# A change to a kernel

A Trainium2 kernel in raw Bass. Each change is traced through the code before it is run; then its result is given, and at the end why.

## The inputs

From the reference program:

~~~python
D_MODEL = 1024
BATCH = 1
SEQ = 512
DEPTH = 2
HEAD_DIM = 64
ROPE_THETA = 10000.0
NORM_EPS = 1e-6
BLOCK = 128
A_HEADS = 6
IDX_HEADS = 8
IDX_DIM = 64
TOPK_MAX = 256
B_GROUPS = ((128, 1), (512, 4), (2048, 16))
B_HEADS_PER_GROUP = 4
B_HEADS = B_HEADS_PER_GROUP * len(B_GROUPS)
C_HEADS = 8
C_KV_HEADS = 2
C_WINDOW = 128
N_BRANCHES = 3
D_FF = 4 * D_MODEL
IN_WIDTHS = (A_HEADS * HEAD_DIM, HEAD_DIM, HEAD_DIM,
             IDX_HEADS * IDX_DIM, IDX_DIM, IDX_HEADS,
             B_HEADS * HEAD_DIM, B_HEADS * HEAD_DIM, B_HEADS * HEAD_DIM,
             C_HEADS * HEAD_DIM, C_KV_HEADS * HEAD_DIM, C_KV_HEADS * HEAD_DIM,
             N_BRANCHES * D_MODEL)
IN_WIDTH = sum(IN_WIDTHS)
SB_HEADS = 4
MLA_HEADS = 4
RWKV_HEADS = 8
SB_WIDTH = SB_HEADS * HEAD_DIM
MLA_WIDTH = MLA_HEADS * HEAD_DIM
RWKV_WIDTH = RWKV_HEADS * HEAD_DIM
MIX_WIDTH = SB_WIDTH + MLA_WIDTH + RWKV_WIDTH
MLA_Q_LORA = 192
MLA_KV_LORA = 128
MLA_NOPE_DIM = 64
MLA_ROPE_DIM = 32
def setup_inputs(seed=0):
    out = dict(first_inputs(seed))
    for name, value in second_inputs(seed + 1).items():
        if name != "x":
            out[name + "_2"] = value
    return out
def setup_inputs(seed=0):
    import zlib
    import numpy as np
    out = dict(_drawn_inputs(seed))
    spreads = {}
    factors = {'idx_k_norm': 3.262,
     'sinks': 8.0,
     'mla_q_norm_2': 8.0,
     'mla_kv_norm_2': 8.0,
     'rwkv_w2_2': 3.809,
     'rwkv_a0_2': 6.695,
     'rwkv_gn_g_2': 8.0,
     'rwkv_gn_b_2': 8.0,
     'ffn_conv_b_2': 8.0}
    for name, (base, spread) in spreads.items():
        noise = np.random.default_rng([zlib.crc32(name.encode()), seed]).standard_normal(out[name].shape)
        drawn = base * np.exp(spread * noise) if base else spread * noise
        out[name] = __import__('jax').numpy.asarray(drawn.astype(out[name].dtype))
    for name, factor in factors.items():
        out[name] = (out[name] * factor).astype(out[name].dtype)
    return out
~~~

## The kernel

This version passes the check below. Parts that the changes do not touch are left out, as marked.

~~~python
from contextlib import ExitStack
import numpy as np
import concourse.bass as bass
from concourse import mybir
F32 = mybir.dt.float32
F32R = mybir.dt.float32r
I32 = mybir.dt.int32
ALU = mybir.AluOpType
ACT = mybir.ActivationFunctionType
AX_X = mybir.AxisListType.X
P = 128
L = 512
# ... lines 13 to 16 left out
HD = 64
A_HEADS, IDX_HEADS, B_GROUP_HEADS, C_HEADS = 6, 8, 4, 8
# ... lines 19 to 21 left out
NEG = -1.0e30
# ... lines 23 to 47 left out
QW = NOPE + RD
PAIRS, CH = 4, 64
NCH = L // CH
# ... lines 51 to 64 left out
(C2_CAUSAL, C2_SBKEEP, C2_SBNEG, C2_TRI, C2_RW, C2_ND, C2_NO, C2_NDT, C2_I4, C2_RESET, C2_COS, C2_SIN) = (
    514, 1026, 1154, 1282, 1410, 1922, 2050, 2178, 2690, 3202, 3714, 4226)
# ... lines 67 to 70 left out
    def up(self, instruction, by=1):
        instruction.then_inc(self.sem, by)
        self.n += by
        return self.sem, self.base + self.n
class Banks:
    def __init__(self, start=0):
        self.fills, self.at, self.next = [start] * 8, {}, 0
    def plan(self, name):
        b = self.next
        self.next = (b + 1) % 8
        self.fills[b] += 1
        self.at[name] = (b, self.fills[b], 0)
    def plan_body(self, names, times):
        at = []
        before = list(self.fills)
# ... lines 86 to 94 left out
def build(nc, d, debug=False, stop=None):
    ctx = ExitStack()
    with ctx:
# ... lines 98 to 109 left out
        cst = place("cst", 4096, 4800)
# ... lines 111 to 113 left out
        ps = ctx.enter_context(nc.psum_tensor("ps", [P, 8, L], F32))
        full = [sem(f"bank{b}_full") for b in range(8)]
        read = [sem(f"bank{b}_read") for b in range(8)]
# ... lines 117 to 122 left out
        S = {n: sem(n) for n in (
            "rope_arg", "rope_sin", "squared", "root", "normed", "swapped", "roped", "ik_squared", "ik_normed",
            "relued", "iscored", "mask_ready", "row_min", "exped", "den_ready", "scaled", "sink_exped", "pt_kept", "o_kept",
            "gate_kept", "gated", "merged_ready", "h_ready", "hidden_kept", "slab_used",
# ... lines 127 to 133 stand in the diff
            nc.gpsimd.sem_clear(range(nums[0], nums[-1] + 1))
            nc.all_engine_barrier()
        ident = cst[:, C1_ID:C1_ID + P]
        ones = cst[:, C1_ONE:C1_ONE + P]
        blk = cst[:, C1_BLK:C1_BLK + P]
        causal = cst[:, C1_CAUSAL:C1_CAUSAL + P]
# ... lines 140 to 152 left out
        def weight_room(tag, at, raws, width=2048):
# ... lines 154 to 157 left out
        with nc.Block() as block:
            @block.sync
            def _(sy):
                for c in range(DC):
                    sy.dma_start(h[:, c, :], d["x"][c]).then_inc(loaded, 16)
                sy.dma_start(cst[:, 0:N_C1], d["cst1"]).then_inc(loaded, 16)
                sy.dma_start(swp[:, 0, :].bitcast(I32), d["pos"]).then_inc(loaded, 16)
            @block.vector
            def _(dve):
# ... lines 167 to 176 left out
                for dst, quarter in ((sin, 0.0), (cos, 0.25)):
# ... lines 178 to 192 left out
                    nc.vector.tensor_scalar(dst, dst, -3.1415925, None, ALU.max).then_inc(S["rope_arg"], 1)
                dve.wait_ge(S["rope_sin"], 2)
                nc.vector.tensor_scalar(sin, sin, cst[:, C1_SIGN:C1_SIGN + 1], None, ALU.mult).then_inc(dve_own, 1)
            @block.scalar
            def _(act):
                for n, dst in enumerate((sin, cos)):
                    act.wait_ge(S["rope_arg"], n + 1)
                    nc.scalar.activation(dst, dst, ACT.Sin).then_inc(S["rope_sin"], 1)
        close_block()
        def bank_to_fill(pe, jobs, name, it=None):
            b, n, per = jobs.at[name]
            if per:
                pe.wait_ge(read[b], it * per + (n - 1))
            elif n > 1:
                pe.wait_ge(read[b], n - 1)
            return b
        def bank_filled(eng, jobs, name, it=None):
            b, n, per = jobs.at[name]
            eng.wait_ge(full[b], it * per + n if per else n)
            return b
        def read_of(jobs, name, it=None):
            b, n, per = jobs.at[name]
            return read[b], (it * per + n if per else n)
# ... lines 216 to 231 left out
        def norm_apply(dve, jobs, name, gain, own, roots, r, x, dst=None):
            b = bank_filled(dve, jobs, name)
            nc.vector.tensor_scalar(r, ps[:, b, :], 1.0 / D, 1e-6, ALU.mult, ALU.add).then_inc(read[b], 1)
# ... lines 235 to 242 left out
        def split_u_hi(act, x):
            for c in range(DC):
                act.wait_ge(S["normed"], c + 1)
                nc.scalar.activation(u_hi[:, c, :], x[:, c % 4, :], ACT.Copy).then_inc(S["u_hi"], 1)
# ... lines 247 to 251 left out
        def split_w_hi(act, W, k, count, width=2048):
            raw, hi, lo = W
            nc.scalar.activation(hi[:, k % 2, 0:width], raw[:, k % raw.shape[1], 0:width], ACT.Copy).then_inc(S["w_hi"], 1)
        def split_w_lo(dve, W, k, count, width=2048):
            raw, hi, lo = W
            dve.wait_ge(S["w_hi"], count)
            nc.vector.tensor_tensor(lo[:, k % 2, 0:width], raw[:, k % raw.shape[1], 0:width],
                                    hi[:, k % 2, 0:width].bitcast(F32), ALU.subtract).then_inc(S["w_lo"], 1)
# ... lines 260 to 263 left out
        def dense_tile(pe, jobs, name, W, k, half, first_wait=None, it=None, x=None, first=0):
# ... lines 265 to 268 left out
            for c in range(DC):
                if first_wait is not None:
                    pe.wait_ge(first_wait, c + 1 + first)
# ... lines 272 to 274 left out
        with nc.Fori(0, DEPTH) as layer:
# ... lines 276 to 296 left out
            with nc.Block() as block:
# ... lines 298 to 331 left out
                def _(act, jobs=jobs):
# ... lines 333 to 337 left out
                    def swap(i, src):
# ... lines 339 to 342 left out
                        for q in range(4):
                            o = q ^ 1
                            nc.scalar.activation(swp[32 * q:32 * q + 32, i % 2, :], src[32 * o:32 * o + 32, :],
                                                 ACT.Copy).then_inc(S["swapped"], 1)
# ... lines 347 to 359 left out
                    for s in range(N_V1):
                        for tb in range(TB):
# ... lines 362 to 365 left out
                            else:
                                nc.scalar.activation(av[:, tb, :], ps[:, b, 0:HD], ACT.Copy)
                                nc.scalar.activation(cv[:, tb, :], ps[:, b, HD:3 * HD], ACT.Copy)
                                nc.scalar.activation(iw[:, tb, :], ps[:, b, 3 * HD:3 * HD + IDX_HEADS], ACT.Copy,
                                                     scale=IDX_HEADS ** -0.5).then_inc(read[b], 1)
# ... lines 371 to 441 left out
            with nc.Block() as block:
# ... lines 443 to 508 left out
                def _(act, jobs=jobs):
                    i = 0
                    for b in range(1, TB):
                        for hd in range(IDX_HEADS):
# ... lines 513 to 515 left out
                            nc.scalar.activation(rel[:, i % 2, 0:(b + 1) * P], ps[:, bank, 0:(b + 1) * P], ACT.Relu,
                                                 scale=HD ** -0.5).then_inc(read[bank], 1)
# ... lines 518 to 557 left out
                def _(dve, jobs=jobs):
# ... lines 559 to 594 left out
                    for s0, s1, s2, s3, s4 in steps():
                        if s0 is not None:
# ... lines 597 to 614 left out
                            first = mn if br == "A" else part[:, 0:1]
                            t = nc.vector.tensor_tensor_reduce(out=sc[:, k % 4, 0:w0], in0=ps[:, bank, 0:w0], in1=mask,
                                                               scale=-(HD ** -0.5), scalar=-NEG, op0=ALU.add, op1=ALU.min,
# ... lines 618 to 806 left out
                            dense_tile(pe, jobs, ("up", t), WF, t // 2, t % 2, it=hf)
# ... lines 808 to 883 left out
        jobs = Banks()
# ... lines 885 to 903 left out
        rr, rk, rv = (rw_in[:, PAIRS * i:PAIRS * (i + 1), :] for i in range(3))
# ... lines 905 to 925 left out
        with nc.Fori(0, DEPTH) as layer:
# ... lines 927 to 931 left out
            with nc.Block() as block:
# ... lines 933 to 963 left out
                def _(act, jobs=jobs):
# ... lines 965 to 976 left out
                    for t in range(N_T2):
                        b = bank_filled(act, jobs, ("t", t))
                        if t < T2_RW:
                            dst = [sbqk[:, 0, :], sbqk[:, 1, :], sbqk[:, 2, :], sbqk[:, 3, :], cq[:, 0, :], cq[:, 1, :],
# ... lines 981 to 1046 left out
            with nc.Block() as block:
                @block.tensor
                def _(pe, jobs=jobs):
# ... lines 1050 to 1072 left out
                    for m, s in steps2():
# ... lines 1074 to 1079 left out
                        if s[1] is not None:
# ... lines 1081 to 1083 left out
                            for c in range(TB):
                                b = bank_to_fill(pe, jobs, ("later", hd, c))
                                for c2 in range(c, TB):
                                    i = nc.tensor.matmul(ps[:, b, (c2 - c) * P:L - c * P],
                                                         cst[:, C2_TRI:C2_TRI + P] if c2 == c else ones,
                                                         x[:, ZO[c2]:ZO[c2 + 1]], start=(c2 == c), stop=(c2 == TB - 1),
                                                         skip_group_check=True)
                                i.then_inc(full[b], 1)
                        if s[2] is not None:
# ... lines 1093 to 1095 left out
                            for c in range(TB):
                                i = nc.tensor.matmul(ps[half(hd), b, c * P:L], sbv[:, c, hd * HD:(hd + 1) * HD],
                                                     zs[hd % 2][:, ZO[c]:ZO[c + 1]], start=(c == 0), stop=(c == TB - 1),
                                                     skip_group_check=True)
# ... lines 1100 to 1132 left out
                def _(act, jobs=jobs):
# ... lines 1134 to 1139 left out
                    for hd in range(MLA_HEADS):
                        b = bank_filled(act, jobs, ("q", hd))
                        nc.scalar.activation(mq[0:QW, hd, :], ps[0:QW, b, :], ACT.Copy).then_inc(read[b], 1)
                        b = bank_filled(act, jobs, ("k", hd))
                        nc.scalar.activation(mk[0:HD, hd, :], ps[0:HD, b, :], ACT.Copy).then_inc(read[b], 1)
                    for tb in range(TB):
                        b = bank_filled(act, jobs, ("mv", tb))
                        nc.scalar.activation(mv[:, tb, :], ps[:, b, 0:256], ACT.Copy).then_inc(read[b], 1)
                    own = Signal(act_own)
                    for m, s in steps2():
                        if s[0] is not None:
# ... lines 1151 to 1155 left out
                            act.wait_ge(*own.up(nc.scalar.activation(x, x, ACT.Exp, scale=-1.0)))
# ... lines 1157 to 1166 left out
                        if m[1] is not None:
# ... lines 1168 to 1170 left out
                            nc.scalar.activation(sc2[:, k % 4, 0:w], sc2[:, k % 4, 0:w], ACT.Exp, bias=small[:, k % 4:k % 4 + 1],
                                                 scale=-1.0, accum_out=small[:, 4 + k % 4:5 + k % 4]).then_inc(S["exped"], 1)
                        if m[2] is not None:
# ... lines 1174 to 1179 left out
                            nc.scalar.activation(pt2[:, k % 2, 0:w], ps[:, b, 0:w], ACT.Copy).then_inc(read[b], 1)
                        if m[3] is not None:
# ... lines 1182 to 1184 left out
                            nc.scalar.activation(o2_hi[half(hd), 2 + hd // 2, tb * P:(tb + 1) * P], ps[half(hd), b, 0:P],
                                                 ACT.Copy).then_inc(S["o_kept"], 1)
# ... lines 1187 to 1213 left out
                def _(dve, jobs=jobs):
# ... lines 1215 to 1218 left out
                    for i, (name, n) in enumerate((("cq_sum", Q_LORA), ("ckv_sum", P))):
                        b = bank_filled(dve, jobs, name)
                        nc.vector.tensor_scalar(mrs[:, i, :], ps[:, b, :], 1.0 / n, 1e-6, ALU.mult, ALU.add).then_inc(read[b], 1)
# ... lines 1222 to 1230 left out
                    nc.vector.tensor_tensor(kr, kr, krs[64:96, :], ALU.add).then_inc(S["kr_ready"], 1)
                    for hd in range(MLA_HEADS):
                        b = bank_filled(dve, jobs, ("qs", hd))
                        tmp = msq[64:96, hd % 2, :]
# ... lines 1235 to 1238 left out
                        nc.vector.tensor_tensor(tmp, ps[64:96, b, :], sn, ALU.mult).then_inc(read[b], 1)
# ... lines 1240 to 1243 left out
                        nc.vector.tensor_tensor(x, x, tmp, ALU.add).then_inc(S["q_ready"], 1)
                    for m, s in steps2():
# ... lines 1246 to 1254 left out
                        if m[0] is not None:
# ... lines 1256 to 1261 left out
                            nc.vector.tensor_tensor_reduce(out=sc2[:, k % 4, 0:w], in0=ps[:, b, 0:w],
                                                           in1=cst[:, C2_CAUSAL + L - w:C2_CAUSAL + L],
                                                           scale=-(QW ** -0.5), scalar=-NEG, op0=ALU.add, op1=ALU.min,
# ... lines 1265 to 1270 left out
                        if s[1] is not None:
                            hd = s[1]
                            for c in range(TB):
                                b = bank_filled(dve, jobs, ("later", hd, c))
                                x = zs[hd % 2][:, ZO[c]:ZO[c + 1]]
                                nc.vector.tensor_tensor(x, x, ps[:, b, 0:L - c * P], ALU.subtract).then_inc(read[b], 1)
# ... lines 1277 to 1281 left out
                        if s[2] is not None:
# ... lines 1283 to 1286 left out
                            nc.vector.tensor_tensor(o2_lo[half(hd), hd // 2, :], ps[half(hd), b, :],
                                                    o2_hi[half(hd), hd // 2, :].bitcast(F32), ALU.subtract).then_inc(read[b], 1)
                        if m[3] is not None:
# ... lines 1290 to 1294 left out
                            x = (half(hd), 2 + hd // 2, slice(tb * P, (tb + 1) * P))
                            nc.vector.tensor_tensor(o2_lo[x], ps[half(hd), b, 0:P], o2_hi[x].bitcast(F32), ALU.subtract)\
                              .then_inc(read[b], 1)
            close_block()
            alpha, beta = place("alpha", 17352, PAIRS, L)[:, :, :], place("beta", 19400, PAIRS, L)[:, :, :]
# ... lines 1300 to 1302 left out
            both = lambda name, at0, at1, *shape: [place(f"{name}{i}", at, *shape) for i, at in enumerate((at0, at1))]
            xs = both("xs", IN2, 21448, PAIRS, 2 * P)
            x3 = both("x3", IN2 + 1024, 22472, 3, PAIRS * P)
            xt = both("xt", IN2 + 2560, 24008, PAIRS, 3 * P)
            m4 = both("m4", 25544, 27592, PAIRS, 4 * P)
            inv = [place(f"inv{i}", 29640 + 512 * i, L)[:, :] for i in range(2)]
            state, rbuf, xbuf = (place(n, 30664 + 512 * i, L)[:, :] for i, n in enumerate(("state", "rbuf", "xbuf")))
# ... lines 1310 to 1318 stand in the diff
            SOLVE = [
                [("p2", "ndt", "nd", "act"), ("p2t", "nd", "ndt", "dve")],
                [("ip4", "p2t", "p2", "plus"), ("wt", "ip2", "q1", "act")],
                [("et", "ip4", "wt", "dve"), ("e", "wt", "ip4", "act")],
                [("m", "et", "no", "act"), ("mt", "no", "et", "dve")],
                [("m2", "mt", "m", "act"), ("m2t", "m", "mt", "dve")],
                [("im4", "m2t", "m2", "plus"), ("f1", "im2", "q2", "act")],
                [("ft", "im4", "f1", "act")],
# ... lines 1327 to 1333 stand in the diff
                    jobs.plan((name, p))
# ... lines 1335 to 1359 stand in the diff
                    pe.wait_ge(*read_of(jobs, (x, c)))
            def chain_pe(pe, jobs, c, what):
                q = c % 2
                b = bank_to_fill(pe, jobs, (what, c))
                if what == "r":
                    pe.wait_ge(S["state_ready"], c + 1)
                    pe.wait_ge(*read_of(jobs, ("first", c, PAIRS - 1)))
                    pe.wait_ge(*read_of(jobs, ("second", c, PAIRS - 1)))
                    pe.wait_ge(S["solved"], PAIRS * (c + 1))
                if what == "x":
                    pe.wait_ge(*read_of(jobs, ("inv", c)))
# ... lines 1371 to 1373 left out
                for p in range(PAIRS):
                    out = ps[:, b, p * P:(p + 1) * P]
                    bt, kt, vt = (xt[q][:, p, i * P:(i + 1) * P] for i in range(3))
                    al, rho = xs[q][:, p, 0:P], xs[q][:, p, P:2 * P]
                    mb, gt, mk2 = (m4[q][:, p, i * P:(i + 1) * P] for i in (1, 2, 3))
                    pairs = {"r": [(al, pr(state, p)), (gt, vt)],
                             "x": [(pr(inv[q], p), pr(rbuf, p))],
                             "t": [(bt, pr(xbuf, p)), (kt, vt)],
                             "y": [(pr(state, p), rho), (pr(xbuf, p), mb), (vt, mk2)]}[what]
                    for i, (lhs, rhs) in enumerate(pairs):
                        m = nc.tensor.matmul(out, lhs, rhs, start=(p == 0 and i == 0),
# ... lines 1385 to 1398 stand in the diff
                    sy.dma_start(lora, d["w2"][bass.ds(layer, 1), S2_LORA, :, 0:1024].rearrange("a p c -> p (a c)"))\
                      .then_inc(loaded, 16)
                    sy.wait_ge(loaded, 16)
                @block.tensor
                def _(pe, jobs=jobs):
                    pe.wait_ge(loaded, 16)
                    pe.wait_ge(S["lora_in"], 1)
                    for name, rows, src in (("w", slice(0, 64), wdad), ("a", slice(64, 128), wdad)):
                        for p in range(PAIRS):
                            b = bank_to_fill(pe, jobs, (name, p))
                            nc.tensor.matmul(ps[:, b, :], lora[rows, p * P:(p + 1) * P], src[rows, :], start=True, stop=True)\
                              .then_inc(full[b], 1)
                    for name, src, sig in (("kk", w4t, "kk_sq"), ("bonus", bonus, "first_masked")):
                        for p in range(PAIRS):
# ... lines 1413 to 1434 stand in the diff
                                    for x in (lhs, rhs):
# ... lines 1436 to 1446 stand in the diff
                            if sig is None:
                                pe.wait_ge(*read_of(jobs, ("y", NCH - 1)))
                            else:
                                pe.wait_ge(S[sig], p + 1)
                            nc.tensor.matmul(ps[:, b, :], blk, src[:, p, :], start=True, stop=True).then_inc(full[b], 1)
                    for p in range(PAIRS):
                        b = bank_to_fill(pe, jobs, ("g", p))
# ... lines 1454 to 1456 left out
                def _(act, jobs=jobs):
# ... lines 1458 to 1465 left out
                    for p in range(PAIRS):
                        nc.scalar.activation(w4t[:, p, :], rk[:, p, :], ACT.Square, scale=prm_col(P2_KK + p))\
# ... lines 1468 to 1471 left out
                    act.wait_ge(S["decayed"], PAIRS)
                    act.wait_ge(S["decayed"], PAIRS + 1)
                    nc.scalar.activation(w2t, w3t, ACT.Exp).then_inc(S["chunk_in"], 1)
# ... lines 1475 to 1492 stand in the diff
                                    b = bank_filled(act, jobs, (what, c - 1))
                                    nc.scalar.activation(rbuf if what == "r" else xbuf, ps[:, b, :], ACT.Copy,
# ... lines 1495 to 1504 stand in the diff
                    for p in range(PAIRS):
                        act.wait_ge(*read_of(jobs, ("var", p)))
                        nc.scalar.activation(w3t[:, p, :], w3t[:, p, :], ACT.Sqrt).then_inc(S["root"], 1)
                    for p in range(PAIRS):
                        act.wait_ge(*read_of(jobs, ("g", p)))
                        nc.scalar.activation(o2_hi[:, 4 + p, :], w1t[:, p, :], ACT.Copy).then_inc(S["o_kept"], 1)
                @block.gpsimd
                def _(pool, jobs=jobs):
# ... lines 1513 to 1540 stand in the diff
                    chain = lambda i: dve.wait_ge(*own.up(i))
                    for p in range(PAIRS):
                        b = bank_filled(dve, jobs, ("kk", p))
                        nc.vector.tensor_scalar(w6t[:, p, :], ps[:, b, :], 1e-12, None, ALU.max).then_inc(read[b], 1)
# ... lines 1545 to 1547 left out
                    for p in range(PAIRS):
                        nc.vector.tensor_tensor_scan(w3t[:, p, :], cst[:, C2_RESET:C2_RESET + L], w1t[:, p, :], 0.0,
                                                     ALU.mult, ALU.add).then_inc(S["decayed"], 1)
                    dve.wait_ge(S["decayed"], PAIRS)
                    nc.vector.tensor_tensor(w1t, w3t, w1t, ALU.subtract).then_inc(S["decayed"], 1)
                    dve.wait_ge(S["kk_root"], PAIRS)
                    chain(nc.vector.reciprocal(w6t, w6t))
                    for p in range(PAIRS):
                        i = own.up(nc.vector.scalar_tensor_tensor(alpha[:, p, :], rk[:, p, :], prm_col(P2_KK + p), w6t[:, p, :],
# ... lines 1557 to 1567 left out
                    for p in range(PAIRS):
                        nc.vector.scalar_tensor_tensor(bonus[:, p, :], rr[:, p, :], prm_col(P2_RK + p), rk[:, p, :],
# ... lines 1570 to 1572 left out
                    chain(nc.vector.tensor_copy(dend, w2t[:, :, CH - 1:L:CH]))
                    nc.vector.tensor_tensor(rr, rr, w2t, ALU.mult).then_inc(S["decayed"], 1)
                    dve.wait_ge(S["chunk_in"], 2)
                    chain(nc.vector.tensor_tensor(beta, beta, w3t, ALU.mult))
                    chain(nc.vector.tensor_tensor(rk, rk, w3t, ALU.mult))
                    dve.wait_ge(S["chunk_in"], 3)
                    chain(nc.vector.tensor_tensor(alpha, alpha, w1t, ALU.mult))
                    for p in range(PAIRS):
                        b = bank_filled(dve, jobs, ("bonus", p))
                        nc.vector.tensor_tensor(bonus[:, p, :], ps[:, b, :], rv[:, p, :], ALU.mult).then_inc(read[b], 1)
                    for p in range(PAIRS):
                        dve.wait_ge(*read_of(jobs, ("bonus", p)))
# ... lines 1585 to 1619 stand in the diff
                                b = bank_filled(dve, jobs, ("t", c - 1))
                                nc.vector.tensor_tensor(state, state, ps[:, b, :], ALU.add).then_inc(read[b], 1)
                                dve.wait_ge(*read_of(jobs, ("t", c - 1)))
# ... lines 1623 to 1628 stand in the diff
                          .then_inc(read[b], 1)
                    for p in range(PAIRS):
                        b = bank_filled(dve, jobs, ("var", p))
                        nc.vector.tensor_scalar(w3t[:, p, :], ps[:, b, :], 1.0 / HD, 64e-5, ALU.mult, ALU.add).then_inc(read[b], 1)
# ... lines 1633 to 1638 left out
                    for p in range(PAIRS):
                        i = own.up(nc.vector.scalar_tensor_tensor(w1t[:, p, :], w1t[:, p, :], prm_col(P2_GNB + p), bonus[:, p, :],
                                                                  ALU.add, ALU.add))
# ... lines 1642 to 1645 left out
                    for p in range(PAIRS):
                        dve.wait_ge(S["o_kept"], p + 1)
                        nc.vector.tensor_tensor(o2_lo[:, 4 + p, :], w1t[:, p, :], o2_hi[:, 4 + p, :].bitcast(F32), ALU.subtract)\
                          .then_inc(S["ln_out"], 1)
# ... lines 1650 to 1677 left out
            def ln_act(act, i):
# ... lines 1679 to 1683 left out
                for c in range(DC):
                    act.wait_ge(S["normed"], DC * i + c + 1)
                    g = (P2_LN1B, P2_LN2B)[i] + c
                    nc.scalar.activation(h[:, c, :], h[:, c, :], ACT.Identity, bias=prm_col(g)).then_inc(S["ln_out"], 1)
                    if i == 0 and c > 0:
                        act.wait_ge(S["ln_out"], c)
                        nc.scalar.activation(u_hi[:, c - 1, :], h[:, c - 1, :], ACT.Copy).then_inc(S["u_hi"], 1)
                if i == 0:
                    act.wait_ge(S["ln_out"], DC)
                    nc.scalar.activation(u_hi[:, DC - 1, :], h[:, DC - 1, :], ACT.Copy).then_inc(S["u_hi"], 1)
            def ln_dve(dve, i, own):
# ... lines 1695 to 1697 left out
                for c in range(DC):
                    nc.vector.tensor_tensor(h[:, c, :], h[:, c, :], nx, ALU.add).then_inc(S["centered"], 1)
                b = bank_filled(dve, jobs, f"var{i + 1}")
                nc.vector.tensor_scalar(nrm, ps[:, b, :], 1.0 / D, 1e-5, ALU.mult, ALU.add).then_inc(read[b], 1)
# ... lines 1702 to 1713 left out
            with nc.Block() as block:
# ... lines 1715 to 1744 left out
                            dense_tile(pe, jobs, ("up", j), W2, j, 1, it=it)
# ... lines 1746 to 1748 left out
                        dense_tile(pe, jobs, ("up", 4 + j), W2, j, 1)
# ... lines 1750 to 1773 left out
                def _(act, jobs=jobs):
# ... lines 1775 to 1782 left out
                    def pair(j, k, it, seq):
                        b = bank_filled(act, jobs, ("conv", j), it)
                        act.wait_ge(S["gelu"], seq + 1)
                        nc.scalar.activation(cv2, ps[:, b, :], ACT.Identity, bias=col(P2_CB, k),
                                             scale=col(P2_CW + 2 * FF2, k)).then_inc(S["mixed"], 1)
# ... lines 1788 to 1791 left out
                        nc.scalar.activation(at(hid2_hi, k), ge, ACT.Copy).then_inc(S["m_hi"], 1)
# ... lines 1793 to 1823 left out
                def _(dve, jobs=jobs):
# ... lines 1825 to 1836 left out
                    def pair(j, k, it, seq):
# ... lines 1838 to 1840 left out
                        nc.vector.scalar_tensor_tensor(x[:, 1:L], ps[:, b, 0:L - 1], col(P2_CW + FF2, k), x[:, 1:L],
                                                       ALU.mult, ALU.add).then_inc(dve_own, 1)
# ... lines 1843 to 1950 left out
def _second_constants():
# ... lines 1952 to 1966 left out
    c[:, C2_NDT:C2_NDT + 4 * P] = np.tile((a < b) & near, (1, 4))
# ... lines 1968 to 1997 left out
        for n, at in (("rwkv_mu", P2_MU), ("rwkv_w0", P2_W0), ("rwkv_a0", P2_A0), ("rwkv_k_k", P2_KK), ("rwkv_k_a", P2_KA),
                      ("rwkv_r_k", P2_RK), ("rwkv_gn_g", P2_GNG), ("rwkv_gn_b", P2_GNB), ("mla_kv_norm", P2_KVN),
                      ("ln1_g", P2_LN1G), ("ln1_b", P2_LN1B), ("ln2_g", P2_LN2G), ("ln2_b", P2_LN2B),
                      ("ffn_conv_w", P2_CW), ("ffn_conv_b", P2_CB)):
# ... lines 2002 to 2020 left out
~~~

## The check

Each version is built for the chip and then run in the instruction-level simulator with its race detector on. The run must end, and the outputs must be finite and agree with the reference within bounds. A version can fail by a data race, a semaphore race, a deadlock, NaN or inf, wrong values, a read of memory that it has not written, or a refusal by the build. The simulator fills memory that was never written with NaN and refuses most reads of bytes that still belong to an earlier tile. The race detector takes semaphore waits and drains, with what follows from them, as order. Queue order serves between TensorE's matmuls and transposes, except in the row-tile case below; on another engine it does not order a compute instruction's write after an earlier compute instruction's read, whatever the distance. It also counts as data races, when nothing orders them, two engines on one PSUM bank and 32-partition quadrant, reads included; two matmuls from different row tiles of one tiling mode into one bank and quadrant; and two Pool instructions in which different Q7 cores both read or both write the same 16 partitions, the cores being counted from each operand's start partition. A wait on an engine's compute instruction covers its earlier compute instructions. Most reads of SBUF or PSUM bytes last written under another tensor's name are refused, padding included.

## Change 1, to the kernel above

~~~diff
--- before.py
+++ after.py
@@ -127,7 +127,7 @@
             "mixed", "w_hi", "w_lo", "sq_used", "u_hi", "u_lo", "m_hi", "m_lo", "down_read", "relu_kept", "hid_sq", "prm_ready", "roots2", "mla_normed", "mla_squared", "kr_ready", "q_ready", "k_ready",
             "sb_abs", "sb_soft", "sb_masked", "sb_arg", "sb_weight", "centered", "shifted", "act_act", "gelu", "lora_in",
             "wa_ready", "kk_sq", "kk_root", "decayed", "chunk_in", "expanded", "first_masked", "sq_plus", "nd_ready",
-            "solved", "rv", "ln_out", "zeroed", "state_ready")}
+            "solved", "alpha_in", "rv", "ln_out", "zeroed", "state_ready")}
         def close_block():
             nums = [s.num for s in sems]
             assert nums == list(range(nums[0], nums[0] + len(nums)))
@@ -1310,9 +1310,12 @@
             dend = place("dend", 32200, PAIRS, NCH)[:, :, :]
             lora = place("lora", IN2 + 4096, 1024)[:, :]
             rs = place("rs", 32232, 16 * 512)[:, :]
-            names = ("nd", "no", "ndt", "q1", "p2", "ip2", "p2t", "ip4", "wt", "et", "e", "m", "mt", "q2", "m2", "m2t")
+            names = ("nd0", "no0", "ndt0", "q10", "nd1", "no1", "ndt1", "q11", "p2", "ip2", "p2t", "ip4", "wt", "et", "e", "mt")
             tmp = {n: rs[:, 512 * i:512 * (i + 1)] for i, n in enumerate(names)}
-            tmp.update(im2=tmp["p2"], im4=tmp["p2t"], f1=tmp["ip2"], ft=tmp["ip4"])
+            tmp.update(im2=tmp["p2"], im4=tmp["p2t"], f1=tmp["ip2"], ft=tmp["ip4"], m2=tmp["wt"], m2t=tmp["et"],
+                       m=tmp["p2t"], q2=tmp["ip4"])
+            def T(name, c):
+                return tmp[name + str(c % 2) if name in ("nd", "no", "ndt", "q1") else name]
             i4 = cst[:, C2_I4:C2_I4 + 512]
             def pr(x, p):
                 return x[:, p * P:(p + 1) * P]
@@ -1327,7 +1330,8 @@
                 [("inv", "e", "ft", "dve")],
             ]
             AFTER = {"p2": ("ip2", ALU.add), "mt": ("q2", ALU.subtract), "m2": ("im2", ALU.add)}
-            CHAIN = {1: "r", 2: "x", 3: "t", 4: "y"}
+            CHAIN = {0: "r", 1: "x", 2: "t", 3: "y"}
+            FRONT = {4: (0,), 5: (1,), 6: (2,), 7: (3,)}
             jobs = Banks()
             for name in ("w", "a"):
                 for p in range(PAIRS):
@@ -1335,25 +1339,28 @@
             for name in ("kk", "bonus"):
                 for p in range(PAIRS):
                     jobs.plan((name, p))
+            def plan_front(c, pairs):
+                for p in pairs:
+                    jobs.plan(("first", c, p))
+                    jobs.plan(("second", c, p))
+            plan_front(0, range(PAIRS))
             for c in range(NCH + 1):
-                if c < NCH:
-                    for p in range(PAIRS):
-                        jobs.plan(("first", c, p))
-                        jobs.plan(("second", c, p))
                 for s in range(len(SOLVE)):
                     if c < NCH:
                         for res, *_ in SOLVE[s]:
                             jobs.plan((res, c))
                     if c > 0 and s in CHAIN:
                         jobs.plan((CHAIN[s], c - 1))
+                    if c + 1 < NCH and s in FRONT:
+                        plan_front(c + 1, FRONT[s])
             for name in ("mean", "var", "g"):
                 for p in range(PAIRS):
                     jobs.plan((name, p))
             def wait_operand(pe, jobs, c, x):
-                if x in ("nd", "no"):
+                if x in ("nd", "no", "ndt"):
                     pe.wait_ge(*read_of(jobs, ("second", c, PAIRS - 1)))
-                elif x == "ndt" or x == "q1":
-                    pe.wait_ge(S["nd_ready"], 2 * c + (1 if x == "ndt" else 2))
+                elif x == "q1":
+                    pe.wait_ge(S["nd_ready"], c + 1)
                 elif x in ("ip2", "q2", "im2"):
                     pe.wait_ge(S["sq_plus"], 3 * c + ("ip2", "q2", "im2").index(x) + 1)
                 else:
@@ -1385,14 +1392,47 @@
                                              stop=(p == PAIRS - 1 and i == len(pairs) - 1), skip_group_check=True)
                 m.then_inc(full[b], 1)
             def expand(pool, c):
+                for i, src in enumerate((beta, rk, rv)):
+                    for hh in range(2):
+                        dst = x3[c % 2][:, i, :].rearrange("p (a b) -> p a b", b=P)[:, :, 64 * hh:64 * hh + 64]
+                        nc.gpsimd.tensor_scalar(dst, src[:, :, c * CH:(c + 1) * CH], cst[:, hh:hh + 1], None, ALU.mult)\
+                          .then_inc(S["expanded"], 1)
+            def expand_act(act, c):
+                for src, at in ((alpha, 0), (rr, P)):
+                    for hh in range(2):
+                        nc.scalar.activation(xs[c % 2][:, :, at + 64 * hh:at + 64 * hh + 64], src[:, :, c * CH:(c + 1) * CH],
+                                             ACT.Copy, scale=cst[:, hh:hh + 1]).then_inc(S["alpha_in"], 1)
+            def front_pe(pe, jobs, c, pairs):
+                pe.wait_ge(S["expanded"], 6 * (c + 1))
+                pe.wait_ge(S["alpha_in"], 4 * (c + 1))
                 q = c % 2
-                t = slice(c * CH, (c + 1) * CH)
-                blocks = [x3[q][:, i, :].rearrange("p (a b) -> p a b", b=P) for i in range(3)]
-                for src, dst, at in ((alpha, xs[q], 0), (rr, xs[q], P), (beta, blocks[0], 0), (rk, blocks[1], 0),
-                                     (rv, blocks[2], 0)):
-                    for hh in range(2):
-                        nc.gpsimd.tensor_scalar(dst[:, :, at + 64 * hh:at + 64 * hh + 64], src[:, :, t],
-                                                cst[:, hh:hh + 1], None, ALU.mult).then_inc(S["expanded"], 1)
+                for p in pairs:
+                    b = bank_to_fill(pe, jobs, ("first", c, p))
+                    bt, kt, vv = (pr(x3[q][:, i, :], p) for i in range(3))
+                    nc.tensor.matmul(ps[:, b, 0:256], bt, xs[q][:, p, :], start=True, stop=False, skip_group_check=True)
+                    nc.tensor.matmul(ps[:, b, 256:512], kt, xs[q][:, p, :], start=False, stop=True, skip_group_check=True)\
+                      .then_inc(full[b], 1)
+                    b = bank_to_fill(pe, jobs, ("second", c, p))
+                    for i, v in enumerate((bt, kt, vv)):
+                        nc.tensor.transpose(ps[:, b, i * P:(i + 1) * P], v, ident)
+                    nc.tensor.matmul(ps[:, b, 384:512], xs[q][:, p, 0:P], bt, start=True, stop=True,
+                                     skip_group_check=True).then_inc(full[b], 1)
+            def front_dve(dve, jobs, c, pairs, own):
+                for p in pairs:
+                    b = bank_filled(dve, jobs, ("first", c, p))
+                    own.up(nc.vector.tensor_tensor(pr(T("ndt", c), p), ps[:, b, 0:P], cst[:, C2_NDT:C2_NDT + P], ALU.mult))
+                    nc.vector.tensor_tensor(m4[c % 2][:, p, :], ps[:, b, :], cst[:, C2_RW:C2_RW + 512], ALU.mult)\
+                      .then_inc(read[b], 1)
+                    b = bank_filled(dve, jobs, ("second", c, p))
+                    own.up(nc.vector.tensor_tensor(pr(T("nd", c), p), ps[:, b, 384:512], cst[:, C2_ND:C2_ND + P], ALU.mult))
+                    dve.wait_ge(*read_of(jobs, ("first", c, p)))
+                    nc.vector.tensor_tensor(pr(T("no", c), p), ps[:, b, 384:512], cst[:, C2_NO:C2_NO + P], ALU.mult)\
+                      .then_inc(S["solved"], 1)
+            def front_act(act, jobs, c, pairs):
+                for p in pairs:
+                    b = bank_filled(act, jobs, ("second", c, p))
+                    act.wait_ge(S["solved"], PAIRS * c + p + 1)
+                    nc.scalar.activation(xt[c % 2][:, p, :], ps[:, b, 0:384], ACT.Copy).then_inc(read[b], 1)
             with nc.Block() as block:
                 @block.sync
                 def _(sy, jobs=jobs):
@@ -1413,22 +1453,8 @@
                             b = bank_to_fill(pe, jobs, (name, p))
                             pe.wait_ge(S[sig], p + 1)
                             nc.tensor.matmul(ps[:, b, :], blk, src[:, p, :], start=True, stop=True).then_inc(full[b], 1)
+                    front_pe(pe, jobs, 0, range(PAIRS))
                     for c in range(NCH + 1):
-                        q = c % 2
-                        if c < NCH:
-                            pe.wait_ge(S["expanded"], 10 * (c + 1))
-                            for p in range(PAIRS):
-                                b = bank_to_fill(pe, jobs, ("first", c, p))
-                                bt, kt, vv = (pr(x3[q][:, i, :], p) for i in range(3))
-                                nc.tensor.matmul(ps[:, b, 0:256], bt, xs[q][:, p, :], start=True, stop=False,
-                                                 skip_group_check=True)
-                                nc.tensor.matmul(ps[:, b, 256:512], kt, xs[q][:, p, :], start=False, stop=True,
-                                                 skip_group_check=True).then_inc(full[b], 1)
-                                b = bank_to_fill(pe, jobs, ("second", c, p))
-                                for i, v in enumerate((bt, kt, vv)):
-                                    nc.tensor.transpose(ps[:, b, i * P:(i + 1) * P], v, ident)
-                                nc.tensor.matmul(ps[:, b, 384:512], xs[q][:, p, 0:P], bt, start=True, stop=True,
-                                                 skip_group_check=True).then_inc(full[b], 1)
                         for s in range(len(SOLVE)):
                             if c < NCH:
                                 for res, lhs, rhs, _ in SOLVE[s]:
@@ -1436,11 +1462,13 @@
                                         wait_operand(pe, jobs, c, x)
                                     b = bank_to_fill(pe, jobs, (res, c))
                                     for p in range(PAIRS):
-                                        m = nc.tensor.matmul(ps[:, b, p * P:(p + 1) * P], pr(tmp[lhs], p), pr(tmp[rhs], p),
+                                        m = nc.tensor.matmul(ps[:, b, p * P:(p + 1) * P], pr(T(lhs, c), p), pr(T(rhs, c), p),
                                                              start=(p == 0), stop=(p == PAIRS - 1), skip_group_check=True)
                                     m.then_inc(full[b], 1)
                             if c > 0 and s in CHAIN:
                                 chain_pe(pe, jobs, c - 1, CHAIN[s])
+                            if c + 1 < NCH and s in FRONT:
+                                front_pe(pe, jobs, c + 1, FRONT[s])
                     for name, src, sig in (("mean", y, None), ("var", w2t, "squared")):
                         for p in range(PAIRS):
                             b = bank_to_fill(pe, jobs, (name, p))
@@ -1475,18 +1503,17 @@
                     act.wait_ge(S["decayed"], PAIRS + 2)
                     nc.scalar.activation(w3t, w3t, ACT.Exp, scale=-1.0).then_inc(S["chunk_in"], 1)
                     nc.scalar.activation(w1t, w1t, ACT.Exp).then_inc(S["chunk_in"], 1)
+                    act.wait_ge(S["zeroed"], 1)
+                    expand_act(act, 0)
+                    expand_act(act, 1)
+                    front_act(act, jobs, 0, range(PAIRS))
                     for c in range(NCH + 1):
-                        if c < NCH:
-                            for p in range(PAIRS):
-                                b = bank_filled(act, jobs, ("second", c, p))
-                                act.wait_ge(S["solved"], PAIRS * c + p + 1)
-                                nc.scalar.activation(xt[c % 2][:, p, :], ps[:, b, 0:384], ACT.Copy).then_inc(read[b], 1)
                         for s in range(len(SOLVE)):
                             if c < NCH:
                                 for res, _, _, who in SOLVE[s]:
                                     if who == "act":
                                         b = bank_filled(act, jobs, (res, c))
-                                        nc.scalar.activation(tmp[res], ps[:, b, :], ACT.Copy).then_inc(read[b], 1)
+                                        nc.scalar.activation(T(res, c), ps[:, b, :], ACT.Copy).then_inc(read[b], 1)
                             if c > 0 and s in CHAIN:
                                 what = CHAIN[s]
                                 if what in "rx":
@@ -1495,10 +1522,14 @@
                                                          scale=-1.0 if what == "r" else 1.0).then_inc(read[b], 1)
                                 if what == "y":
                                     b = bank_filled(act, jobs, (what, c - 1))
+                                    if c + 1 < NCH:
+                                        expand_act(act, c + 1)
                                     src = ps[:, b, :].rearrange("p (a b) -> p a b", b=P)
                                     t = slice((c - 1) * CH, c * CH)
                                     nc.scalar.activation(y[0:64, :, t], src[0:64, :, 0:64], ACT.Copy)
                                     nc.scalar.activation(y[64:128, :, t], src[64:128, :, 64:128], ACT.Copy).then_inc(read[b], 1)
+                            if c + 1 < NCH and s in FRONT:
+                                front_act(act, jobs, c + 1, FRONT[s])
                     for p in range(PAIRS):
                         act.wait_ge(*read_of(jobs, ("mean", p)))
                         nc.scalar.activation(w2t[:, p, :], w1t[:, p, :], ACT.Square).then_inc(S["squared"], 1)
@@ -1513,28 +1544,11 @@
                     pool.wait_ge(S["zeroed"], 1)
                     nc.gpsimd.memset(state, 0.0).then_inc(S["state_ready"], 1)
                     expand(pool, 0)
-                    for c in range(NCH + 1):
-                        ndt = tmp["ndt"]
-                        if c < NCH:
-                            pool.wait_ge(*read_of(jobs, ("second", c, PAIRS - 1)))
-                            pool.wait_ge(S["solved"], PAIRS * (c + 1))
-                            nc.gpsimd.tensor_tensor(ndt.rearrange("p (a b) -> p a b", b=P), m4[c % 2][:, :, 0:P],
-                                                    cst[:, C2_NDT:C2_NDT + 512].rearrange("p (a b) -> p a b", b=P), ALU.mult)\
-                              .then_inc(S["nd_ready"], 1)
-                            pool.wait_ge(S["nd_ready"], 2 * c + 1)
-                            nc.gpsimd.tensor_tensor(tmp["q1"], i4, ndt, ALU.subtract).then_inc(S["nd_ready"], 1)
-                        for s in range(len(SOLVE)):
-                            if c < NCH:
-                                for res, *_ in SOLVE[s]:
-                                    if res in AFTER:
-                                        dst, op = AFTER[res]
-                                        pool.wait_ge(*read_of(jobs, (res, c)))
-                                        nc.gpsimd.tensor_tensor(tmp[dst], i4, tmp[res], op).then_inc(S["sq_plus"], 1)
-                            if s == 5 and c + 1 < NCH:
-                                if c > 0:
-                                    b, n, _ = jobs.at["y", c - 1]
-                                    pool.wait_ge(full[b], n)
-                                expand(pool, c + 1)
+                    for c in range(NCH):
+                        if c + 1 < NCH:
+                            expand(pool, c + 1)
+                        pool.wait_ge(S["solved"], PAIRS * (c + 1))
+                        nc.gpsimd.tensor_tensor(T("q1", c), i4, T("ndt", c), ALU.subtract).then_inc(S["nd_ready"], 1)
                 @block.vector
                 def _(dve, jobs=jobs):
                     own = Signal(dve_own)
@@ -1585,35 +1599,24 @@
                     dve.wait_ge(S["decayed"], PAIRS + 2)
                     chain(nc.vector.tensor_copy(small[:, 40:41], bonus[:, 0, 0:1]))
                     nc.vector.tensor_copy(small[:, 41:42], small[:, 40:41]).then_inc(S["zeroed"], 1)
+                    front_dve(dve, jobs, 0, range(PAIRS), own)
                     for c in range(NCH + 1):
-                        q = c % 2
-                        if c < NCH:
-                            if c > 0:
-                                b, n, _ = jobs.at["inv", c - 1]
-                                dve.wait_ge(full[b], n)
-                            for p in range(PAIRS):
-                                b = bank_filled(dve, jobs, ("first", c, p))
-                                nc.vector.tensor_tensor(m4[q][:, p, :], ps[:, b, :], cst[:, C2_RW:C2_RW + 512], ALU.mult)\
-                                  .then_inc(read[b], 1)
-                                dve.wait_ge(*read_of(jobs, ("first", c, p)))
-                                b = bank_filled(dve, jobs, ("second", c, p))
-                                own.up(nc.vector.tensor_tensor(pr(tmp["nd"], p), ps[:, b, 384:512], cst[:, C2_ND:C2_ND + P], ALU.mult))
-                                nc.vector.tensor_tensor(pr(tmp["no"], p), ps[:, b, 384:512], cst[:, C2_NO:C2_NO + P], ALU.mult)\
-                                  .then_inc(S["solved"], 1)
                         for s in range(len(SOLVE)):
                             if c < NCH:
                                 for res, _, _, who in SOLVE[s]:
-                                    if who == "act":
-                                        continue
-                                    b = bank_filled(dve, jobs, (res, c))
-                                    dst = inv[q] if res == "inv" else tmp[res]
-                                    if who == "plus":
-                                        i = nc.vector.tensor_tensor(dst, ps[:, b, :], i4, ALU.add)
-                                    else:
-                                        i = nc.vector.tensor_copy(dst, ps[:, b, :])
-                                    i.then_inc(read[b], 1)
-                            if c > 0 and s in CHAIN and CHAIN[s] == "y" and c < NCH:
-                                pass
+                                    if who != "act":
+                                        b = bank_filled(dve, jobs, (res, c))
+                                        dst = inv[c % 2] if res == "inv" else T(res, c)
+                                        if who == "plus":
+                                            i = nc.vector.tensor_tensor(dst, ps[:, b, :], i4, ALU.add)
+                                        else:
+                                            i = nc.vector.tensor_copy(dst, ps[:, b, :])
+                                        i.then_inc(read[b], 1)
+                                for res, *_ in SOLVE[s]:
+                                    if res in AFTER:
+                                        dst, op = AFTER[res]
+                                        dve.wait_ge(*read_of(jobs, (res, c)))
+                                        nc.vector.tensor_tensor(tmp[dst], i4, tmp[res], op).then_inc(S["sq_plus"], 1)
                             if c > 0 and s in CHAIN and CHAIN[s] == "y":
                                 b, n, _ = jobs.at["y", c - 1]
                                 dve.wait_ge(full[b], n)
@@ -1623,6 +1626,8 @@
                                 st = state.rearrange("p (a b) -> p a b", b=P)
                                 nc.vector.tensor_tensor(st, st, dend[:, :, c - 1:c].to_broadcast([P, PAIRS, P]), ALU.mult)\
                                   .then_inc(S["state_ready"], 1)
+                            if c + 1 < NCH and s in FRONT:
+                                front_dve(dve, jobs, c + 1, FRONT[s], own)
                     for p in range(PAIRS):
                         b = bank_filled(dve, jobs, ("mean", p))
                         nc.vector.scalar_tensor_tensor(w1t[:, p, :], ps[:, b, :], -1.0 / HD, y[:, p, :], ALU.mult, ALU.add)\
~~~

### Trace

1. Hunks in order.
- Semaphore list: adds `alpha_in`.
- `names`, `tmp.update`, `T`: nd/no/ndt/q1 doubled by parity, still 16 slots of `rs`; new aliases m2=wt, m2t=et, m=p2t, q2=ip4.
- `CHAIN` moves to steps 0..3; `FRONT` puts pair p of chunk c+1 at step 4+p.
- Bank plan: front 0 first, later fronts after steps 4..7.
- `wait_operand`: ndt waits on read of `("second", c, 3)`; q1 on `nd_ready >= c+1`.
- `expand` (Pool, x3, 6 increments), `expand_act` (ScalarE, xs, 4 increments of `alpha_in`), `front_pe/dve/act`.
- PE loop calls `front_pe`.
- ScalarE: waits `zeroed`, runs `expand_act` 0 and 1, and `expand_act(c+1)` inside "y".
- Pool loop: reduced to `expand(c+1)` and q1; its waits on read of second, on AFTER results and on `full` of `("y", c-1)` go.
- VectorE: `front_dve`, AFTER ops; the wait on `full` of `("inv", c-1)` goes.

2. Counts. `expand` gives 3×2 = 6 and `front_pe` waits `6*(c+1)`; `expand_act` gives 2×2 = 4 against `4*(c+1)`. `expand_act` runs for chunks 0, 1, then c+1 for c = 1..6, which covers 2..7. `nd_ready` rises once per chunk, `solved` four times, `sq_plus` three times in the order ip2, q2, im2. SOLVE has 8 entries, so steps 4..7 exist. The totals agree.

3. Banks. The plan order (solve results, chain, front) matches the PE, ScalarE and VectorE loops. Bank "first" is read twice by VectorE only, with `read[b]` on the second read. Bank "second" is read by VectorE, then by ScalarE behind `act.wait_ge(S["solved"], PAIRS * c + p + 1)`, so two engines never meet on it. Each bank has one `read` increment.

4. ndt is now `ps[:, b, 0:P]` times `C2_NDT`, where it was `m4[:, :, 0:P]` times `C2_NDT`. Equality depends on the first block of `C2_RW`, whose line is left out. Visibility: ndt is written before `no` on VectorE, `no` raises `solved`, ScalarE waits on it and raises read of second, which PE waits on. Ordered.

5. Aliases, slot by slot.
- Slot p2t holds p2t, m, im4. p2t is last read by matmul ip4 (step 1). ScalarE writes m after `full` of m (step 3), later in PE order. m is read by m2, m2t (step 4); im4 is written after `full` of im4 (step 5). im4 is read by ft (step 6); the next p2t follows `full` of the next chunk's step 0.
- Slot ip4 holds ip4, q2, ft. ip4 is read by et and e (step 2); q2 is written after read of mt (step 3). q2 is read by f1 (step 5); ft is written after `full` of ft (step 6).
- m2 over wt: wt last read at step 2, m2 written at step 4. The AFTER read of m2 raises `sq_plus`, which f1 waits on, well before the next wt.
- m2t over et: et last read by m (step 3), overwritten after `full` of m2t.
- im2 over p2: written after read of m2, p2 last read by PE at step 1. The next ScalarE write of p2 follows f1 in PE order.
All are slices of one tensor `rs`, so no name conflict arises. No alias is overwritten while live.

6. xs, written by `expand_act`. Its readers are front c, "r" and "y" of chunk c. At iteration c, `bank_filled(act, jobs, ("y", c - 1))` precedes `expand_act(act, c + 1)`, and xs[(c+1)%2] is xs[(c-1)%2]; "y" of c-1 is its last PE reader. The Trainium skill, "TensorE: Matmul & The Clock Gate", states that matmuls start and end in program order, so that `full` covers the earlier readers too. The sources alpha and rr are covered by `zeroed`. Closed by that wait.

7. m4, xt, nd-set for chunk c+1. These are written after `full` of `("first", c+1, p)` or second, issued at step 4 or later of iteration c, after "y" of c-1 (step 3) and all solves of c-1. That replaces the removed wait on inv. Pool's read of ndt(c-1) raises `nd_ready`, waited on by wt of c-1, earlier in PE order. q1(c) is written after `solved >= 4(c+1)`, which follows front c and so f-steps of c-2. Ordered.

8. x3, written by Pool. The loop is `expand(pool, c + 1)`, then `pool.wait_ge(S["solved"], PAIRS * (c + 1))`, then q1.
- c=0: expand 1 writes x3[1], untouched by PE so far; wait `solved >= 4`.
- c=1: expand 2 writes x3[0]. Is every PE read of x3[0] by front 0 finished? `solved >= 4` comes from the `no` write of pair 3, behind `full` of `("second", 0, 3)`, whose increment sits on the last matmul of front 0. chain_pe takes bt, kt, vt from xt, not x3. The data hazard closes.
- c=6: expand 7 writes x3[1] after `solved >= 24`, the end of front 5. Same closure.

9. The semaphore `expanded`. PE waits `expanded >= 6` for front 0, and it must mean that the six writes of expand 0 are done. Pool issues expand 0 and, at c=0, expand 1 with no wait between: twelve increments in a row. Can different increments meet 6? All come from one engine. The Trainium skill, "GPSIMD Engine Reference", says each core takes instructions in turn and an instruction completes when all eight cores finish it, so instruction n+1 cannot complete before n. The sixth increment is that of the sixth instruction. For `alpha_in` ScalarE is strict FIFO. Each has a single incrementing engine, as do `nd_ready`, `sq_plus` (now VectorE only) and `solved`.

10. Pool neighbours. All Pool operands of this block start at partition 0 with 128 partitions, so each core touches its own 16. Consecutive expand writes hit disjoint columns. expand c+2 rewriting x3 after expand c: `solved` depends on front c, which waited `expanded >= 6(c+1)`. Covered.

11. Same-engine order on VectorE. AFTER for p2 waits read of p2 (ScalarE), for mt on its own copy, for m2 on ScalarE. q2 over ip4 is write after write on VectorE, ordered through PE's wait on read of ip4 and `full` of mt. ip2 over f1: ScalarE wrote f1, ft waited its read, and p2 of the next chunk follows. state: "r" and "y" of c-1 read it; "t" is step 2 and "y" step 3. VectorE's printed lines wait `full` of `("y", c-1)` and then add bank "t" into state, so the update follows the "y" read.

12. Deadlock. Bank sequence per iteration: steps 0..3 three fills each, steps 4, 5 four each, steps 6, 7 three each. Bank "t" (step 2, third fill) is read after "y" is filled, three fills later; its reuse comes eight fills later, at step 5. "r" at step 0 needs `state_ready >= c`, raised at step 3 of the previous iteration, and "x" needs inv(c-1) from step 7. Front c+1 needs `alpha_in`, given at step 3 after "y". wt of c needs q1(c), after front c. ScalarE's new wait on `zeroed` follows its `chunk_in` increments, which VectorE needs before `zeroed`. No cycle. rbuf: written after `full` of "r", after the previous "x"; the waits of "x" on "r" and of "t" on "x" are in left-out lines.

13. Legality. `activation` Copy with `scale=cst[:, hh:hh + 1]` is a per-partition SBUF pointer; the Trainium skill, "ScalarE: Activation LUTs", allows scale as a `[128,1]` pointer operand. VectorE ops take one PSUM input. Space is unchanged.

14. Weighing. No unordered access, shared-count wait or cycle follows from the printed lines. The riskiest new access is Pool's rewrite of x3[c%2] after the wait on "y" was removed, closed by `pool.wait_ge(S["solved"], PAIRS * (c + 1))` of the prior trip. Open points are the unseen `C2_RW` mask and chain waits. The forecast is a pass.

Verdict before the run: it passes the check (chance of passing: 72 in 100).

### Result

The version passed the check.

## Why change 1 passed

A near version failed with a data race:

~~~text
PsumBankConflict: PSUM bank conflict (core 0): DVE READ(ps) and the earlier Activation READ(ps) both use PSUM bank 0, partitions 0-31, and nothing orders them: the earlier instruction is Activation instruction #1420 and engine DVE is only synchronized with Activation instructions through #1419.
Prior Instruction I-10819 : ACT Activation wait:S[bank0_full]>=4 out=[dt.float32@rs_9237_set+4096:[[8192, 128], [1, 512]]] in=[dt.float32@ps_set:[[4096, 128], [1, 512]], 0, 1, 0] func=ActivationFunctionType.Copy  update:S[bank0_read]++1
[cut]
~~~

From that version to this one:

~~~diff
--- before.py
+++ after.py
@@ -1605,6 +1605,6 @@
                             if c < NCH:
                                 for res, _, _, who in SOLVE[s]:
-                                    b = bank_filled(dve, jobs, (res, c)) if who != "act" or res in AFTER else None
                                     if who != "act":
+                                        b = bank_filled(dve, jobs, (res, c))
                                         dst = inv[c % 2] if res == "inv" else T(res, c)
                                         if who == "plus":
@@ -1616,6 +1616,6 @@
                                     if res in AFTER:
                                         dst, op = AFTER[res]
-                                        nc.vector.tensor_tensor(tmp[dst], i4, ps[:, jobs.at[res, c][0], :], op)\
-                                          .then_inc(S["sq_plus"], 1)
+                                        dve.wait_ge(*read_of(jobs, (res, c)))
+                                        nc.vector.tensor_tensor(tmp[dst], i4, tmp[res], op).then_inc(S["sq_plus"], 1)
                             if c > 0 and s in CHAIN and CHAIN[s] == "y":
                                 b, n, _ = jobs.at["y", c - 1]
~~~

The exposed place is the `AFTER` ops, moved from Pool to VectorE. Their inputs `p2` and `m2` sit in banks that ScalarE evacuates. The rule comes from the check and agrees with the Trainium skill, "PSUM — Partial Sum Buffer": two engines on one bank and quadrant collide, reads against reads included.

This version keeps VectorE off those banks. It waits with `dve.wait_ge(*read_of(jobs, (res, c)))`, which ScalarE's copy raises, and then reads the SBUF copy `tmp[res]`.

The near version read `ps[:, jobs.at[res, c][0], :]` after only `bank_filled`, the same `full` count that releases ScalarE. Both engines were then free to read the bank together.

The message fits chunk 0. I-10819 writes `rs` at +4096, which is slot 8 × 512, `p2`. The plan makes 24 fills over the eight banks first (`w`, `a`, `kk`, `bonus` four each, front 0 eight), so `("p2", 0)` is the fourth fill of bank 0, matching `bank0_full>=4`. The VectorE instruction is cut from the message; it is likely the op that writes `ip2`.

That read raised no `read[b]`, but the refill of the bank still came after it: the op raises `sq_plus`, which PE waits on before `wt` or `f1`, and both are issued before that bank is filled again.

On a chip. No chip run of this version is shown, and a pass in the simulator leaves that open.

The trace in hindsight. Step 11 held the deciding line, the `AFTER` wait on the read of `p2` and `m2`. It treated that wait as operand order only. Step 3 did not check the solve banks for two readers, and step 14 ranked `x3` as the riskiest access instead.

Step 5 is false in "et last read by m": `("mt", "no", "et", "dve")` reads `et` after `m`. Both are in solve step 3, so the closure by `full` of `m2t` stands.

Step 4 rested on the left-out `C2_RW` mask, and step 12 on the left-out chain waits. The pass settles both for the simulator and these inputs.

To carry over. When an op moves to VectorE and its input is a matmul result that ScalarE evacuates, check whether it reads the bank or the SBUF copy. It has to be ordered against ScalarE's copy, here by a wait on ScalarE's `read` increment, since a shared wait on `full` alone releases both engines onto the bank together.
